# A change to a kernel

A Trainium2 kernel in raw Bass. Each change is traced through the code before it is run; then its result is given, and at the end why.

## The inputs

From the reference program:

~~~python
D_MODEL = 1024
BATCH = 1
SEQ = 512
DEPTH = 2
GRID_W = 64
CTX_LEN = 256
HEAD_DIM = 64
NA_HEADS = 8
NA_WIN_H = 8
NA_WIN_W = 16
GQA_Q_HEADS = 8
GQA_KV_HEADS = 2
GQA_REP = GQA_Q_HEADS // GQA_KV_HEADS
NA_WIDTH = NA_HEADS * HEAD_DIM
GQA_Q_WIDTH = GQA_Q_HEADS * HEAD_DIM
GQA_KV_WIDTH = GQA_KV_HEADS * HEAD_DIM
IN_SIZES = (NA_WIDTH, NA_WIDTH, NA_WIDTH, GQA_Q_WIDTH, GQA_KV_WIDTH, GQA_KV_WIDTH, D_MODEL, D_MODEL)
IN_COLS = sum(IN_SIZES)
IN_SPLITS = tuple(int(v) for v in np.cumsum(IN_SIZES)[:-1])
D_FF = -(-(8 * D_MODEL) // (3 * 256)) * 256
Q_BLOCK = 128
ROPE_THETA = 10000.0
EPS = 1e-6
SCALE = HEAD_DIM ** -0.5
DEPTH_2 = 1
CHUNK = 64
PLE_DIM = 256
D_MIX = D_MODEL
D_CONV = D_MIX // 2
D_LRU = D_MIX - D_CONV
CONV_HEADS = 8
LRU_HEADS = 8
LRU_HEAD_DIM = D_LRU // LRU_HEADS
CONV_WIDTH = 31
LRU_CONV_WIDTH = 4
LRU_C = 8.0
N_GROUPS = 4
EXPERTS_PER_GROUP = 8
N_EXPERTS = N_GROUPS * EXPERTS_PER_GROUP
TOP_K = 2
D_EXPERT = D_MODEL // 2
ROUTE_BLOCK = 128
def setup_inputs(seed=0):
    out = dict(first_inputs(seed))
    for name, value in second_inputs(seed + 1).items():
        if name != "x":
            out[name + "_2"] = value
    return out
def setup_inputs(seed=0):
    import zlib
    import numpy as np
    out = dict(_drawn_inputs(seed))
    spreads = {}
    factors = {'norm1': 4.526,
     'na_rpb': 4.149,
     'q_gain': 8.0,
     'k_gain': 8.0,
     'conv_dw_b_2': 2.967,
     'conv_ln_b_2': 3.854,
     'lru_b_r_2': 8.0,
     'lru_b_i_2': 13.361,
     'b_group_2': 4.986,
     'b_expert_2': 5.378,
     'g_ple_2': 7.754,
     'g_ple_proj_2': 2.884}
    for name, (base, spread) in spreads.items():
        noise = np.random.default_rng([zlib.crc32(name.encode()), seed]).standard_normal(out[name].shape)
        drawn = base * np.exp(spread * noise) if base else spread * noise
        out[name] = __import__('jax').numpy.asarray(drawn.astype(out[name].dtype))
    for name, factor in factors.items():
        out[name] = (out[name] * factor).astype(out[name].dtype)
    return out
~~~

## The kernel

This version passes the check below. Parts that the changes do not touch are left out, as marked.

~~~python
import concourse.bass as bass
from concourse import mybir
from contextlib import ExitStack
import numpy as np
P = 128
D = 1024
KD = D // P
NL, NC = 512, 256
T = NL + NC
LAYERS = 2
FF = 2816
KF = FF // P
HD = 64
GRID = 64
# ... lines 15 to 68 left out
CST = {"ident": 0, "ones": 128, "blk": 256, "rot": 384, "cos": 512, "sin": 1024, "namask": 1536, "iota": 1600,
       "tri": 1664, "one": 1792, "eidx": 1920, "fold": 1956}
NCST = 1956 + 2
def attention_units(l):
    return [(na, t, qb, half) for na in (True, False) for t in range(4)
            for qb in range(6 if l == 0 else 4) for half in range(2)]
TAPS, LTAPS = 31, 4
PE_CONV = (2, 3)
NG4, NE = 4, 32
CAP = 64
PAIRS = NE // 2
NR = NG4 + NE
def build(nc, stream, vecs, consts, xT, ctxT, rpb, experts, router, router_b, lru_w, w_ple, pT, w_gate, out):
    fp32 = mybir.dt.float32
    f32r = mybir.dt.float32r
    ALU = mybir.AluOpType
    ACT = mybir.ActivationFunctionType
    AX = mybir.AxisListType
    ds = bass.ds
    es = ExitStack()
    with es:
        def sb(name, shape):
            return es.enter_context(nc.sbuf_tensor(name, shape, fp32))
        def sem(name):
            return es.enter_context(nc.semaphore(name))
        rows = nc.dram_tensor("bias_rows", (LAYERS * 120, GRID, 128), fp32, kind="Internal").ap()
        rows_in = sem("bias_rows_copied")
        X = sb("X", [P, KD, T])
        def at(name, first, size, dtype=fp32):
            with ExitStack() as place:
                if first:
                    place.enter_context(nc.sbuf_tensor(f"below_{name}", [P, first], fp32))
                return place.enter_context(nc.sbuf_tensor(name, [P, size], dtype))
        B0 = 16384
        ring = at("ring", 0, RING * SLOT).rearrange("p (r n) -> p r n", n=SLOT)
        h_parts = at("h_parts", 4096, 2 * KD * T, f32r)
        B = at("first_block", B0, 26112)
        BR = at("half_slots", B0 + 22016, 4 * D, f32r)
        y_parts = at("y_parts", B0 + 9216, 2 * KD * T, f32r)
        g_parts = at("hidden_parts", B0 + 4608, 2 * KH * T, f32r)
# ... lines 109 to 114 stand in the diff
        total_i = nc.sbuf_tensor("total_i", [P, 1], mybir.dt.int32)
        total_i = es.enter_context(total_i)
        lam8 = sb("lam8", [P, 8, 4])
        vec = sb("vec", [P, NV])
        cst = sb("cst", [P, NCST])
        sc2 = sb("sc2", [P, KD, 32])
        mrow = sb("mod_rows", [P, 256])
        mod = sb("mod", [P, LAYERS * 48, 2])
        amod = sb("amod", [P, LAYERS * 2, KD, 2])
        inv = sb("inverse_sums", [P, 2, P])
        small = sb("small", [P, 4, 8])
        qg8 = sb("qg8", [P, LAYERS])
        epsc = sb("epsc", [P, 1])
        def view(t, at, *shape):
            n = int(np.prod(shape))
            ap = t[:, at:at + n]
            return ap.rearrange("p (a b) -> p a b", b=shape[-1]) if len(shape) == 2 else ap
        HS = [view(h_parts, i * KD * T, KD, T) for i in range(2)]
        SR = [view(BR, i * 2 * D, 2, D) for i in range(2)]
        KNA, Y = view(B, 0, 4, T), view(B, 3072, 8, T)
        QNA, QG = view(B, 3072, 4, T), view(B, 6144, 4, T)
        KG = view(B, 9216, 1, T)
        V = view(B, 9984, 6, 640)
        RAWH, SQH, NGH, CGH = (view(B, 13824 + i * 1536, 2, T) for i in range(4))
        PB = view(B, 13824, 3, T)
        PT = view(B, 13824 + 3 * T, 3, T)
        BIAS = view(B, 13824 + 6 * T, 4, 14 * GRID)
        YS2 = [view(y_parts, i * KD * T, KD, T) for i in range(2)]
        M = Y
        MS2 = YS2
        RAW, SQ, CG = view(B, 0, 2, T), view(B, 1536, 2, T), view(B, 3072, 2, T)
        NG = SQ
        TM = view(B, 4608, 4, T)
        GS = [view(g_parts, i * KH * T, KH, T) for i in range(2)]
        RAW2, NG2, CG2 = view(UW, 19968, 2, T), view(UW, 24576, 2, T), view(UW, 26112, 2, T)
        H = view(h_plain, 0, KD, T)
        ps = [es.enter_context(nc.psum_tensor(f"ps{i}", [P, 1024], fp32)) for i in range(4)]
        ident = cst[:, 0:128]
        onesm = cst[:, CST["ones"]:CST["ones"] + P]
# ... lines 154 to 179 left out
        h_sum = sem("h_even_tiles")
        h_hi, h_lop, h_lov = sem("h_upper"), sem("h_lower_even"), sem("h_lower_odd")
        y_hi, y_lo = sem("y_or_m_upper"), sem("y_or_m_lower")
        gs_hi, gs_lo = sem("hidden_upper"), sem("hidden_lower")
        v_t, v_k = sem("v_turned"), sem("v_kept")
        g_sq = sem("head_squares")
        g_ms = sem("head_mean_square")
        g_rt = sem("head_rooted")
        g_rr = sem("head_rstd")
        g_n = sem("head_normed")
        g_rot = sem("head_rotated")
        g_cos = sem("head_cos")
        g_sin = sem("head_sin")
        g_q = sem("head_roped")
        bias_in = [sem(f"bias_in{i}") for i in range(4)]
        bias_ok = sem("bias_ready")
        s_sc, s_m1, s_m2 = sem("scores_done"), sem("window_max"), sem("context_max")
        s_mx = sem("max_ready")
        s_exp, s_tr, s_pta, s_ptb = sem("exp_done"), sem("turned"), sem("turned_kept_a"), sem("turned_kept_b")
        s_pv, s_ri, s_dg, s_y = sem("pv_done"), sem("rowsum_inverse"), sem("inverse_diagonal"), sem("y_kept")
        mod_kept, mod_turned, sc_zero = sem("mod_rows_kept"), sem("mod_turned"), sem("c_zeroed")
        merged = sem("merged_ready")
        mod_sum = sem("mod_summed")
        small_q = sem("query_gain_ready")
        small_ok = sem("small_ready")
        xo = sem("x_out")
        UC = view(UW, 0, 4, TAPS - 1 + NL)
        XL = view(UW, 2176, 4, LTAPS - 1 + NL)
        GL = view(UW, 4240, 4, NL)
        CV = view(UW, 6288, 4, NL)
        XR = view(UW, 8336, 4, NL)
        LA = view(UW, 10384, 4, NL)
        LU = view(UW, 12432, 4, NL)
        LH = view(UW, 14480, 4, NL)
        TH = view(UW, 16528, 4, NL)
        WB = UW[:, 23040:24064].rearrange("p (g t n) -> p g t n", g=2, t=4)
        DG = UW[:, 21504:23040].rearrange("p (i n) -> p i n", n=P)
        NDG = 12
        MR = UW[:, 0:12 * SLOT].rearrange("p (q n) -> p q n", n=SLOT)
# ... lines 219 to 225 stand in the diff
        EB = view(UW, 8192, KD, NL)
# ... lines 227 to 232 stand in the diff
            if c < 3:
                at = 19968 + 4608 + c * D + k * P
                return UW[:, at:at + P]
            return H[:, k // 2, NL + (k % 2) * P:NL + (k % 2 + 1) * P]
        def htok_half(c, q):
            if c < 3:
                at = 19968 + 4608 + c * D + q * 4 * P
                return UW[:, at:at + 4 * P].rearrange("p (a b) -> p a b", a=2)
            return H[:, 2 * q:2 * q + 2, NL:NL + 2 * P]
        zeroed = sem("pads_zeroed")
        wb_in, wb_zero = sem("lru_weights_in"), sem("lru_weights_zeroed")
        chain = sem("vector_chain")
        lam_e, lam_a = sem("lambda_exp"), sem("lambda_abs")
        h2 = sem("plain_h_ready")
        conv_t = sem("conv_taps")
        conv_p, conv_k = sem("conv_products"), sem("conv_kept")
        diag, lconv = sem("diagonals"), sem("short_conv_ready")
        gpe, gact = sem("lru_gate_products"), sem("lru_gates_ready")
        lth, lexp, lm2, lsq = sem("lru_tanh"), sem("lru_decay"), sem("lru_square"), sem("lru_root")
        ylru, lnm, lnc, lns = sem("lru_branch_ready"), sem("ln_mean"), sem("ln_centred"), sem("ln_squares")
        lnv, lnr, lnn, yconv = sem("ln_variance"), sem("ln_rooted"), sem("ln_normed"), sem("conv_branch_ready")
        r_in, rl, re1, re2 = sem("router_in"), sem("route_logits"), sem("route_exp_in"), sem("route_exp")
        r_mask, r_pos, r_ok = sem("route_mask"), sem("route_positions"), sem("route_ready")
# ... lines 256 to 262 stand in the diff
        m_sc, m_add = sem("scattered"), sem("added_to_x")
        p_in, e_pe, e_k, e_sq, e_ms = sem("ple_in"), sem("e_products"), sem("e_kept"), sem("e_squares"), sem("e_mean")
        e_rt, e_ok = sem("e_rooted"), sem("e_ready")
        pg_pe, pg_a, pg_in = sem("ple_gate_product"), sem("ple_gate"), sem("ple_gate_loaded")
        m_eq, m_dec, r_lam = sem("places_found"), sem("places_lowered"), sem("lambda_ready")
        def rtile(at, a, b):
            return scr[:, at:at + a * b].rearrange("p (a b) -> p a b", b=b)
        rexp = [scr[:, 848:864], scr[:, 904:908]]
        block = es.enter_context(nc.Block())
        def pieces(nt):
            return [(a, min(a + 512, nt)) for a in range(0, nt, 512)]
        NGS = {n: NG if n < 5 else NG2 for n in range(9)}
        CGS = {n: CG if n < 5 else CG2 for n in range(9)}
        U0 = [0, len(attention_units(0))]
        def updating_step(n, m):
            if n % 2:
                return 2 * SLOT0[n // 2, "w_o"] + m
            return 2 * SLOT0[n // 2 - 1, "ffn_out1"] + 4 * (m // 2) + 2 + m % 2
        def raw_half(s):
            n = s // 2
            w = ring[:, n % RING, 0:CHUNKS[n] * 256].rearrange("p (k n) -> p k n", n=256)
            return w[:, :, (s % 2) * P:(s % 2 + 1) * P]
        def part(x, s):
            return SR[x][:, s % 2, 0:CHUNKS[s // 2] * P].rearrange("p (k n) -> p k n", n=P)
        def ev(who, s, per=0, i=0):
            if isinstance(i, int):
                return evacuated(who, s + per * i)
            return (evacuated(who, s + per) - evacuated(who, s)) * i + evacuated(who, s)
        @block.sync
        def _(sp):
            def load(n, i=0):
                m = n - RING
                if m >= 0 and SPLIT[2 * m]:
                    sp.wait_ge(lo_done, 8 * i + splits(2 * m + 1))
                elif m >= 0:
                    sp.wait_ge(steps, 8 * i + (2 * m + 2))
                k = CHUNKS[n]
                sp.dma_start(ring[:, n % RING, 0:k * 256],
                             stream[ds(4 * i + n, 1), :, 0:k * 256].rearrange("a p n -> p (a n)"))\
                  .then_inc(loaded[n % RING], 16)
            def load_phase(n0, count):
# ... lines 304 to 306 left out
                if rounds > 0:
                    with sp.Fori(1, 1 + rounds) as i:
# ... lines 309 to 330 left out
            sp.dma_start(scr[:, 5120:7168], w_ple).then_inc(p_in, 16)
            sp.dma_start(scr[:, 7168:8192], pT).then_inc(p_in, 16)
            sp.wait_ge(r_ok, 1)
            total = sp.value_load(total_i[0:1, 0:1], min_val=PAIRS, max_val=PAIRS * (NL // CAP))
            with sp.Fori(1, total) as i:
                j = i % PAIRS
                for q in range(12):
                    sp.wait_ge(m_steps, 12 * i + (q // 2 * 2 - 10))
                    sp.dma_start(MR[:, q, :], experts[ds(j, 1), q].rearrange("a p n -> p (a n)")).then_inc(m_load[q], 16)
            sp.wait_ge(m_steps, 12 * total)
# ... lines 341 to 347 left out
        def _(pe):
# ... lines 349 to 403 left out
            for l in range(LAYERS):
# ... lines 405 to 421 left out
                def turn_v(j, s):
# ... lines 423 to 428 left out
                    for c in range(6):
                        last = nc.tensor.transpose(ps[2][:, c * P:(c + 1) * P], RAWH[:, (j + 1) % 2, c * P:(c + 1) * P],
                                                   ident)
# ... lines 432 to 524 left out
                with pe.Fori(1, 4) as i:
# ... lines 526 to 531 left out
                for hf in range(2):
# ... lines 533 to 538 left out
                    with pe.Fori(0, (KH - 3) // 2) as i:
# ... lines 540 to 550 left out
                    with pe.Fori(1, 4) as i:
# ... lines 552 to 600 left out
                    wait_half(s)
                w = ring[:, (s // 2) % RING, :].rearrange("p (k n) -> p k n", n=256)
                for n, k in enumerate((4, 5, 6, 7, 0, 1, 2, 3)):
                    if j == 0 and k < 4:
                        pe.wait_ge(yconv, k + 1)
                    rhs = CV[:, k, :] if k < 4 else LH[:, k - 4, :]
                    last = nc.tensor.matmul(ps[s % 2][:, 0:NL], w[:, k, (s % 2) * P:(s % 2 + 1) * P], rhs,
                                            start=n == 0, stop=n == KD - 1)
                last.then_inc(steps, 1)
            spread_sum(6, NL)
            pe.wait_ge(r_in, 32)
            pe.wait_ge(lnr, 1)
            pe.wait_ge(h2, 16)
            for c in range(4):
                for k in range(KD):
                    last = nc.tensor.matmul(ps[3][:, c * 64:c * 64 + NR], H[:, k, c * P:(c + 1) * P], WR[:, k, :],
                                            start=k == 0, stop=k == KD - 1)
            last.then_inc(rl, 1)
            pe.wait_ge(rooted, 7)
            for c in range(3):
                if c < 2:
                    wait_half(2 * N_STREAM + c)
                for k in range(KD):
                    last = nc.tensor.transpose(ps[c][:, k * P:(k + 1) * P], H[:, k, c * P:(c + 1) * P], ident)
                last.then_inc(ht, 1)
            pe.wait_ge(htk_a, 1)
            pe.wait_ge(htk_v, 1)
            for k in range(KD):
                last = nc.tensor.transpose(ps[0][:, k * P:(k + 1) * P], H[:, k, 3 * P:4 * P], ident)
            last.then_inc(ht, 1)
            pe.wait_ge(r_mask, 1)
            for c in range(4):
                for b in range(c + 1):
                    nc.tensor.matmul(ps[3][:, c * 32:(c + 1) * 32], tri if b == c else ones1, SEL[:, b * 32:(b + 1) * 32],
                                     start=b == 0, stop=b == c)
            for b in range(4):
                last = nc.tensor.matmul(ps[3][:, 128:160], ones1, SEL[:, b * 32:(b + 1) * 32], start=b == 0, stop=b == 3)
            last.then_inc(r_pos, 1)
            pe.wait_ge(htk_a, 4)
# ... lines 640 to 656 stand in the diff
                    for kk in range(2):
                        q = 4 * w13 + 2 * kk
                        pe.wait_ge(m_load[q], 16 * i + 16)
                        pe.wait_ge(m_load[q + 1], 16 * i + 16)
                        for k in range(4):
                            for x in range(2):
                                w = MR[:, q + x, k * 512:(k + 1) * 512]
                                last = nc.tensor.matmul(ps[1][CAP * x:CAP * x + CAP, 512 * w13:512 * w13 + 512],
# ... lines 665 to 670 stand in the diff
                last.then_inc(m_gt, 1)
                pe.wait_ge(m_gk, i + 1)
                for kk in range(2):
                    q = 8 + 2 * kk
                    pe.wait_ge(m_load[q], 16 * i + 16)
                    pe.wait_ge(m_load[q + 1], 16 * i + 16)
                    for k in range(2):
                        for n in range(2):
                            for x in range(2):
                                w = MR[:, q + x, k * D + 512 * n:k * D + 512 * n + 512]
                                last = nc.tensor.matmul(ps[2][CAP * x:CAP * x + CAP, 512 * n:512 * n + 512],
# ... lines 682 to 694 stand in the diff
                if m >= 2:
                    pe.wait_ge(e_sq, m - 1)
                for k in range(2):
                    last = nc.tensor.matmul(ps[m % 2][:, 0:NL], WP[:, k, m * P:(m + 1) * P], PTT[:, k, :],
                                            start=k == 0, stop=k == 1)
                last.then_inc(e_pe, 1)
            spread_sum(7, NL)
            for m in range(KD):
                pe.wait_ge(e_sq, m + 1)
                last = nc.tensor.matmul(ps[3][:, 0:NL], onesm, EQ[:, m, :], start=m == 0, stop=m == KD - 1)
            last.then_inc(e_ms, 1)
            for m in range(KD):
                if m % 2 == 0:
                    pe.wait_ge(pg_in, 64)
                if m >= 2:
                    pe.wait_ge(pg_a, m - 1)
                w = MR[:, m // 2, :].rearrange("p (k n) -> p k n", n=256)
                for k in range(KD):
                    if m == 0:
                        pe.wait_ge(h2, 17 + k)
                    last = nc.tensor.matmul(ps[m % 2][:, 0:NL], w[:, k, (m % 2) * P:(m % 2 + 1) * P], H[:, k, 0:NL],
                                            start=k == 0, stop=k == KD - 1)
                last.then_inc(pg_pe, 1)
            spread_sum(8, NL)
        @block.scalar
        def _(act):
            act.dma_start(vec[:, :], vecs).then_inc(inputs, 16)
            act.dma_start(cst[:, :], consts).then_inc(inputs, 16)
            for k in range(KD):
                act.dma_start(X[:, k, 0:NL], xT[k * P:(k + 1) * P, :]).then_inc(x_loaded, 16)
                act.dma_start(X[:, k, NL:T], ctxT[k * P:(k + 1) * P, :]).then_inc(x_loaded, 16)
            act.wait_ge(inputs, 32)
            act.wait_ge(sc_zero, 1)
            act.activation(sc2[:, :, 0:2], vcol("c2", 0, 16).rearrange("p (k n) -> p k n", n=2), ACT.Silu)\
               .then_inc(silu_done, 1)
            def keep_mod(n):
                act.wait_ge(steps, 2 * n + 2)
                act.activation(mrow[:, :], ps[3][:, 512:768], ACT.Copy).then_inc(mod_kept, 1)
            def squares(n, nt, tiles=range(KD)):
# ... lines 734 to 748 left out
            def upper_h(l, which, nt):
                n = 2 * l + which
                for k in range(KD):
# ... lines 752 to 758 left out
                    if k % 2 == 0:
                        last.then_inc(h_sum, 1)
                        act.wait_ge(h_sum, 4 * n + k // 2 + 1)
                        last = act.activation(HS[0][:, k, 0:nt], TM[:, k % 4, 0:nt], ACT.Copy)
                    last.then_inc(h_hi, 1)
            def upper(s, per=0, i=0):
# ... lines 765 to 768 left out
                act.activation(part(0, s), raw_half(s), ACT.Copy).then_inc(hi_done, 1)
            act.wait_ge(small_ok, 1)
            squares(0, T)
            for l in range(LAYERS):
# ... lines 773 to 781 left out
                def keep_head(t):
# ... lines 783 to 788 left out
                    act.activation(RAWH[:, t % 2, 0:nt], ps[s % 2][:, 0:nt], ACT.Copy).then_inc(evac["A"], 1)
# ... lines 790 to 796 left out
                def keep_v_features(j, s):
# ... lines 798 to 804 left out
                    act.activation(RAWH[:, (j + 1) % 2, 0:T], ps[s % 2][:, 0:T], ACT.Copy).then_inc(evac["A"], 1)
                def keep_v(j):
                    at = 512 if j == 0 else (j - 1) * P
                    act.wait_ge(v_t, 5 * l + j + 1)
                    act.activation(V[:, :, at:at + P], ps[2][:, 0:T].rearrange("p (c n) -> p c n", n=P), ACT.Copy)\
# ... lines 810 to 817 left out
                for j in range(4):
                    step_done(s + j)
                    act.activation(KNA[:, j, :], ps[(s + j) % 2][:, 0:T], ACT.Copy).then_inc(evac["A"], 1)
# ... lines 821 to 823 left out
                for j in range(4):
                    step_done(s + j)
                    act.activation(QNA[:, j, 0:ntq], ps[(s + j) % 2][:, 0:ntq], ACT.Copy, scale=QSCALE)\
# ... lines 827 to 839 left out
                for i in range(NU + 4):
                    if 2 <= i < NU + 2:
# ... lines 842 to 844 left out
                        if units[i - 2][2] < 4:
                            act.wait_ge(s_tr, 2 * u + 1)
                            act.activation(PT[:, u % 3, 0:512], ps[2][:, 0:512], ACT.Copy).then_inc(s_pta, 1)
                        else:
                            act.wait_ge(s_tr, 2 * u + 2)
                            act.activation(small[:, 3, 7:8], epsc[:, 0:1], ACT.Copy).then_inc(s_pta, 1)
                    if i < NU:
# ... lines 852 to 856 left out
                        act.activation(PB[:, u % 3, c0:T], ps[i % 2][:, c0:T], ACT.Exp, bias=small[:, 0, u % 8:u % 8 + 1],
                                       accum_out=small[:, 1, u % 8:u % 8 + 1]).then_inc(s_exp, 1)
# ... lines 859 to 861 left out
                    if i >= 4 and i % 2 == 0:
# ... lines 863 to 865 left out
                        act.activation(Y[:, (0 if na else 4) + t, qb * P:(qb + 1) * P],
                                       ps[3][:, P * (w % 2):P * (w % 2) + P], ACT.Copy).then_inc(s_y, 1)
# ... lines 868 to 872 left out
                for k in range(KD):
                    act.activation(YS2[0][:, k, 0:nt], Y[:, k, 0:nt], ACT.Copy).then_inc(y_hi, 1)
# ... lines 875 to 888 left out
                with act.Fori(1, 4) as i:
                    gates(i)
                act.wait_ge(steps, 2 * SLOT0[l, "w_o"])
                for k in range(KD):
                    act.wait_ge(merged, 8 * l + k + 1)
                    act.activation(MS2[0][:, k, 0:nt], M[:, k, 0:nt], ACT.Copy).then_inc(y_hi, 1)
# ... lines 895 to 899 left out
                for hf in range(2):
                    s0 = 2 * SLOT0[l, f"ffn_in{hf}"]
                    done = (2 * l + hf) * KH
                    def hidden(j0, j1, i=0):
                        for j in range(j0, j1):
# ... lines 905 to 916 left out
                            act.activation(dst, src, ACT.Copy).then_inc(gs_hi, 1)
                    hidden(0, 3)
                    with act.Fori(0, (KH - 3) // 2) as i:
# ... lines 920 to 941 left out
            for t in range(4):
                s = s0 + 8 + t
                act.wait_ge(steps, s + 1)
                act.activation(XL[:, t, LTAPS - 1:LTAPS - 1 + NL], ps[s % 2][:, 0:NL], ACT.Copy).then_inc(evac["A"], 1)
            for t in range(4):
                s = s0 + 12 + t
                act.wait_ge(steps, s + 1)
                act.activation(GL[:, t, :], ps[s % 2][:, 0:NL], ACT.Gelu_apprx_tanh).then_inc(evac["A"], 1)
            for j in range(8):
                t, g = j // 2, j % 2
                act.wait_ge(gpe, j + 1)
                act.activation((LA, LU)[g][:, t, :], ps[2 + (j % 4) // 2][:, 512 * (j % 2):512 * (j % 2) + 512],
                               ACT.Sigmoid, bias=vcol(("b_r", "b_i")[g], t)).then_inc(gact, 1)
            act.wait_ge(r_lam, 1)
            for t in range(4):
                act.wait_ge(gact, 2 * t + 1)
                act.activation(TH[:, t, :], LA[:, t, :], ACT.Tanh, scale=lam8[:, 6, t:t + 1]).then_inc(lth, 1)
            for t in range(4):
                act.wait_ge(lth, t + 1)
                act.activation(LA[:, t, :], LA[:, t, :], ACT.Exp, scale=lam8[:, 7, t:t + 1]).then_inc(lexp, 1)
            for n, t in enumerate(PE_CONV):
                act.wait_ge(conv_p, TAPS * (n + 1))
                act.activation(CV[:, t, :], ps[n][:, 0:NL], ACT.Identity, bias=vcol("conv_b", t)).then_inc(conv_k, 1)
            for t in range(4):
                act.wait_ge(lm2, t + 1)
                act.activation(TH[:, t, :], TH[:, t, :], ACT.Sqrt).then_inc(lsq, 1)
            for t in range(4):
                act.wait_ge(lnc, t + 1)
                act.wait_ge(ylru, t + 1)
                act.activation(TH[:, t, :], CV[:, t, :], ACT.Square).then_inc(lns, 1)
            act.wait_ge(lnv, 1)
            act.activation(RAW2[:, 0, 0:NL], ps[3][:, 0:NL], ACT.Sqrt, bias=epsc[:, 0:1], scale=2.0).then_inc(lnr, 1)
            for t in range(4):
                act.wait_ge(lnn, t + 1)
                act.activation(CV[:, t, :], CV[:, t, :], ACT.Silu, scale=vcol("ln_g", t), bias=vcol("ln_b", t))\
                   .then_inc(yconv, 1)
            squares(6, NL)
            root(6, NL)
            for c in range(4):
                if c == 3:
                    for n in range(2):
                        act.wait_ge(re1, n + 1)
                        act.activation(rexp[n], rexp[n], ACT.Exp).then_inc(re2, 1)
                act.wait_ge(ht, c + 1)
                act.activation(htok_half(c, 0), ps[c % 3][:, 0:512].rearrange("p (a b) -> p a b", a=2), ACT.Copy)\
# ... lines 987 to 1003 stand in the diff
                act.wait_ge(e_pe, m + 1)
                act.activation(EB[:, m, :], ps[m % 2][:, 0:NL], ACT.Copy).then_inc(e_k, 1)
                act.activation(EQ[:, m, :], ps[m % 2][:, 0:NL], ACT.Square).then_inc(e_sq, 1)
            root(7, NL)
            act.wait_ge(e_ms, 1)
            act.activation(RE, ps[3][:, 0:NL], ACT.Sqrt, bias=epsc[:, 0:1]).then_inc(e_rt, 1)
            for m in range(KD):
                act.wait_ge(pg_pe, m + 1)
                if m >= 2:
                    act.wait_ge(x_upd, 8 + m - 1)
                act.activation(PG[:, m % 2, :], ps[m % 2][:, 0:NL], ACT.Sigmoid).then_inc(pg_a, 1)
            squares(8, NL)
            root(8, NL)
        @block.gpsimd
        def _(pool):
            def sum_squares(n, nt, tiles=range(KD)):
                total, sq = NGS[n], CGS[n]
                for m in tiles:
                    pool.wait_ge(squared, 8 * n + m + 1)
                    if m == 0:
                        nc.gpsimd.tensor_copy(total[:, 0, 0:nt], sq[:, 0, 0:nt]).then_inc(summed, 1)
                    else:
                        pool.wait_ge(summed, 8 * n + m)
                        nc.gpsimd.tensor_tensor(total[:, 0, 0:nt], total[:, 0, 0:nt], sq[:, m % 2, 0:nt], ALU.add)\
                            .then_inc(summed, 1)
            def lower(s, per=0, i=0):
                if not is_split(s):
                    return
                pool.wait_ge(hi_done, per * i + splits(s))
                nc.gpsimd.tensor_tensor(part(1, s), raw_half(s), part(0, s).bitcast(fp32), ALU.subtract)\
                    .then_inc(lo_done, 1)
            def lower_h(n, nt):
                for k in range(0, KD, 2):
                    pool.wait_ge(h_hi, 8 * n + k + 1)
                    nc.gpsimd.tensor_tensor(HS[1][:, k, 0:nt], TM[:, k % 4, 0:nt], HS[0][:, k, 0:nt].bitcast(fp32),
                                            ALU.subtract).then_inc(h_lop, 1)
            nc.gpsimd.memset(sc2[:, :, :], 0.0).then_inc(sc_zero, 1)
            nc.gpsimd.memset(epsc[:, :], EPS).then_inc(small_ok, 1)
            sum_squares(0, T)
# ... lines 1043 to 1063 left out
            for l in range(LAYERS):
# ... lines 1065 to 1094 left out
                with pool.Fori(0, 4) as i:
# ... lines 1096 to 1101 left out
                for hf in range(2):
                    s0 = 2 * SLOT0[l, f"ffn_in{hf}"]
                    with pool.Fori(0, KH // 2) as i:
# ... lines 1105 to 1129 left out
            for c in range(TAPS * len(PE_CONV)):
# ... lines 1131 to 1133 left out
                nc.gpsimd.tensor_scalar(DG[:, c % NDG, :], ident, vcol("conv_w", 4 * d + t), None, ALU.mult)\
# ... lines 1135 to 1138 left out
        def _(dve):
# ... lines 1140 to 1143 left out
            def times_rstd(n, nt):
# ... lines 1145 to 1149 left out
                def lower_h(k):
                    dve.wait_ge(h_hi, 8 * n + k + 1)
                    for kind, a, b in kinds():
                        last = nc.vector.scalar_tensor_tensor(out=HS[1][:, k, a:b], in0=TM[:, k % 4, a:b],
                                                              scalar=mod[:, 48 * l + 24 * which + k, kind:kind + 1],
                                                              in1=HS[0][:, k, a:b].bitcast(fp32), op0=ALU.add,
                                                              op1=ALU.subtract)
# ... lines 1157 to 1192 left out
            for l in range(LAYERS):
# ... lines 1194 to 1225 left out
                for i in range(NU + 4):
                    if i < NU:
# ... lines 1228 to 1231 left out
                        if na and qb < 4:
                            h = 2 * t + half
                            dve.wait_ge(bias_ok, 8 * l + h + 1)
                            at = (6 - 2 * qb) * GRID
                            nc.vector.tensor_tensor(ps[i % 2][:, 0:512], ps[i % 2][:, 0:512],
                                                    BIAS[:, h % 4, at:at + 512], ALU.add).then_inc(s_m1, 1)
# ... lines 1238 to 1241 left out
                    if 1 <= i < NU + 1:
# ... lines 1243 to 1249 left out
                        nc.vector.tensor_scalar(inv[:, u % 2, :], ident, small[:, 2, c:c + 1], None, ALU.mult)\
# ... lines 1251 to 1265 left out
                def lower_y(parts, src, first):
                    for k in range(KD):
                        dve.wait_ge(y_hi, first + k + 1)
                        nc.vector.tensor_tensor(parts[1][:, k, 0:nt], src[:, k, 0:nt], parts[0][:, k, 0:nt].bitcast(fp32),
                                                ALU.subtract).then_inc(y_lo, 1)
# ... lines 1271 to 1288 left out
                with dve.Fori(1, 4) as i:
# ... lines 1290 to 1303 left out
                for hf in range(2):
                    s0 = 2 * SLOT0[l, f"ffn_in{hf}"]
                    done = (2 * l + hf) * KH
                    def hidden(j0, j1, i=0):
                        for j in range(j0, j1):
# ... lines 1309 to 1319 left out
                            nc.vector.tensor_tensor(dst, g, hi.bitcast(fp32), ALU.subtract).then_inc(gs_lo, 1)
                    hidden(0, 3)
                    with dve.Fori(0, (KH - 3) // 2) as i:
# ... lines 1323 to 1425 left out
            col4 = [scr[:, 880 + 4 * i:884 + 4 * i] for i in range(8)]
            gmax, gbest, gsum, m1, b1, m2, dif, den = col4
            def hottest(hot, vals, eq, cand, top, best, n):
# ... lines 1429 to 1431 left out
                link(nc.vector.scalar_tensor_tensor(out=cand, in0=eq, scalar=100.0, in1=idx, op0=ALU.mult,
                                                    op1=ALU.subtract))
# ... lines 1434 to 1441 left out
            nc.vector.tensor_tensor(GSH, g4, over(gmax, NG4), ALU.subtract).then_inc(re1, 1)
# ... lines 1443 to 1448 left out
            hottest(OH2, EM, EQU, CAND, m2, b1, NE)
            mask = r3(SEL[:, 0:128], NE)
            nc.vector.tensor_tensor(mask, OH1, OH2, ALU.add).then_inc(r_mask, 1)
            nc.vector.tensor_tensor(dif, m2, m1, ALU.subtract).then_inc(re1, 1)
            for c in range(4):
                dve.wait_ge(ht, c + 1)
                nc.vector.tensor_copy(htok_half(c, 1), ps[c % 3][:, 512:1024].rearrange("p (a b) -> p a b", a=2))\
                    .then_inc(htk_v, 1)
            dve.wait_ge(re2, 2)
            link(nc.vector.tensor_reduce(gsum, GSH, AX.X, ALU.add))
            link(nc.vector.tensor_scalar(den, dif, 1.0, None, ALU.add))
            link(nc.vector.tensor_tensor(gsum, gsum, den, ALU.mult))
            link(nc.vector.reciprocal(m1, gsum))
            link(nc.vector.tensor_tensor(m2, m1, dif, ALU.mult))
            link(nc.vector.tensor_tensor(OH1, OH1, over(m1, NE), ALU.mult))
            link(nc.vector.tensor_tensor(OH2, OH2, over(m2, NE), ALU.mult))
            link(nc.vector.tensor_tensor(gate[:, :, :], OH1, OH2, ALU.add))
            dve.wait_ge(r_pos, 1)
            link(nc.vector.scalar_tensor_tensor(out=pos[:, :, :], in0=r3(ps[3][:, 0:128], NE), scalar=1.0, in1=mask,
                                                op0=ALU.add, op1=ALU.mult))
            link(nc.vector.tensor_scalar(pos[:, :, :], pos[:, :, :], -1.0, None, ALU.add))
            cnt = scr[:, 912:944]
            link(nc.vector.tensor_copy(cnt, ps[3][:, 128:160]))
            link(nc.vector.tensor_reduce(gmax[:, 0:1], cnt, AX.X, ALU.max))
            passes = scr[:, 944:952]
            link(nc.vector.tensor_scalar(passes, cst[:, CST["iota"]:CST["iota"] + 8], float(CAP), None, ALU.mult))
            link(nc.vector.tensor_tensor(passes, passes, gmax[:, 0:1].to_broadcast([P, 8]), ALU.is_lt))
            link(nc.vector.tensor_reduce(gmax[:, 1:2], passes, AX.X, ALU.add))
            link(nc.vector.tensor_scalar(gmax[:, 2:3], gmax[:, 1:2], float(PAIRS), None, ALU.mult))
            nc.vector.tensor_copy(total_i[:, :], gmax[:, 2:3]).then_inc(r_ok, 1)
            dve.wait_ge(r_ok, 1)
            total = dve.value_load(total_i[0:1, 0:1], min_val=PAIRS, max_val=PAIRS * (NL // CAP))
            iota = cst[:, CST["iota"]:CST["iota"] + CAP]
            sel4 = SEL.rearrange("p (c x n) -> p c x n", c=4, x=2)
            selg4 = SELG.rearrange("p (c x n) -> p c x n", c=4, x=2)
            shape4 = [P, 4, 2, CAP]
            def select(j, first=False):
                two = pos[:, :, ds(2 * j, 2)] if not first else pos[:, :, 0:2]
                wts = gate[:, :, ds(2 * j, 2)] if not first else gate[:, :, 0:2]
# ... lines 1488 to 1514 stand in the diff
            link(nc.vector.reciprocal(RE, RE))
            dve.wait_ge(e_k, 8)
            for m in range(KD):
                nc.vector.scalar_tensor_tensor(out=EB[:, m, :], in0=EB[:, m, :], scalar=vcol("g_proj", m), in1=RE,
                                               op0=ALU.mult, op1=ALU.mult).then_inc(e_ok, 1)
            for m in range(KD):
                dve.wait_ge(pg_a, m + 1)
                dve.wait_ge(e_ok, m + 1)
                link(nc.vector.tensor_tensor(PG[:, m % 2, :], PG[:, m % 2, :], EB[:, m, :], ALU.mult))
                nc.vector.tensor_tensor(X[:, m, 0:NL], X[:, m, 0:NL], PG[:, m % 2, :], ALU.add).then_inc(x_upd, 1)
            rstd(8, NL)
            for k in range(KD):
                nc.vector.scalar_tensor_tensor(out=X[:, k, 0:NL], in0=X[:, k, 0:NL], scalar=vcol("g_final", k),
                                               in1=NGS[8][:, 1, 0:NL], op0=ALU.mult, op1=ALU.mult).then_inc(x_upd, 1)
def slots(w):
    k, n = w.shape
    return w.reshape(k // P, P, n // 256, 256).transpose(2, 1, 0, 3).reshape(n // 256, P, -1)
def lay_out(x):
    f = np.float32
    z = np.zeros((N_STREAM, P, SLOT), f)
    def put(l, name, blocks):
        n = SLOT0[l, name]
        for b in blocks:
            z[n:n + b.shape[0], :, :b.shape[2]] = b
            n += b.shape[0]
    for l in range(LAYERS):
        wm, w = x["w_mod"][l], x["w_in"][l]
        if l == 0:
            put(0, "mod_head", [slots(wm[:, :2048])])
            put(0, "mod_rest", [slots(wm[:, 2048:]), slots(x["w_mod"][1][:, :2048])])
        else:
            put(1, "mod_rest", [slots(wm[:, 2048:])])
        naq, nak, nav, gq, gk, gv, ga, gb = np.split(w, np.cumsum([512, 512, 512, 512, 128, 128, 1024]), axis=1)
        order = [h for t in range(4) for h in (t, t + 4)]
        gq = gq.reshape(D, 8, HD)[:, order].reshape(D, 512)
        put(l, "gq", [slots(gq)])
        put(l, "gkv", [slots(np.concatenate([gk, gv], axis=1))])
        put(l, "nak", [slots(nak)])
# ... lines 1553 to 1585 left out
    def chunks(w, rows, per):
        w = w.reshape(PAIRS, 2, rows // P // per, per, P, -1).transpose(0, 2, 1, 4, 3, 5)
        return w.reshape(PAIRS, -1, P, SLOT)
# ... lines 1589 to 1639 left out
~~~

## The check

Each version is built for the chip and then run in the instruction-level simulator with its race detector on. The run must end, and the outputs must be finite and agree with the reference within bounds. A version can fail by a data race, a semaphore race, a deadlock, NaN or inf, wrong values, a read of memory that it has not written, or a refusal by the build. The simulator fills memory that was never written with NaN and refuses most reads of bytes that still belong to an earlier tile. The race detector takes semaphore waits and drains, with what follows from them, as order. Queue order serves between TensorE's matmuls and transposes, except in the row-tile case below; on another engine it does not order a compute instruction's write after an earlier compute instruction's read, whatever the distance. It also counts as data races, when nothing orders them, two engines on one PSUM bank and 32-partition quadrant, reads included; two matmuls from different row tiles of one tiling mode into one bank and quadrant; and two Pool instructions in which different Q7 cores both read or both write the same 16 partitions, the cores being counted from each operand's start partition. A wait on an engine's compute instruction covers its earlier compute instructions. Most reads of SBUF or PSUM bytes last written under another tensor's name are refused, padding included.

## Change 1, to the kernel above

~~~diff
--- before.py
+++ after.py
@@ -109,6 +109,7 @@
         scr = at("scratch", 0, 8192)
         h_plain = at("h_plain", 8192, KD * T)
         UW = at("second_block", 14336, 28160)
+        m_parts = at("expert_parts", 8192, KD * T, f32r)
         es.enter_context(nc.sbuf_tensor("common_memory", [P, 42496], fp32))
         gate = sb("gate", [P, 4, NE])
         pos = sb("pos", [P, 4, NE])
@@ -219,7 +220,9 @@
         XG = view(scr, 0, KD, 2 * CAP)
         SEL, SELG, SELT, GH = (scr[:, 1024 + 512 * i:1536 + 512 * i] for i in range(4))
         GT = view(scr, 3072, 4, 2 * CAP)
-        YS = scr[:, 4096:5120]
+        mp = m_parts.rearrange("p (a b) -> p a b", b=T)
+        PICK = mp[:, 0, 0:NL]
+        YP = [mp[:, 2 + 2 * i:4 + 2 * i, 0:NL] for i in range(2)]
         WP = view(scr, 5120, 2, D)
         PTT = view(scr, 7168, 2, NL)
         SGM = UW[:, 27648:28160]
@@ -227,6 +230,7 @@
         EQ = view(UW, 14336, KD, NL)
         PG = view(UW, 12288, 2, NL)
         RE = UW[:, 13312:13824]
+        wslot = sb("wslot", [P, 1])
         WR = sb("wr", [P, KD, NR])
         rb = sb("rb", [P, NR])
         def htok(c, k):
@@ -256,7 +260,8 @@
         ht, htk_a, htk_v = sem("tokens_turned"), sem("tokens_kept_a"), sem("tokens_kept_v")
         m_load = [sem(f"expert_slot{q}_loaded") for q in range(12)]
         m_steps = sem("expert_slots_used")
-        m_sel, m_selt, m_seltk = sem("selection_ready"), sem("selection_turned"), sem("selection_kept")
+        m_sel, m_selt = sem("selection_ready"), sem("selection_turned")
+        m_w, m_pick = sem("slot_weights_ready"), sem("picks_ready")
         m_xg, m_xga, m_xgv = sem("tokens_gathered"), sem("gathered_kept_a"), sem("gathered_kept_v")
         m_act, m_g, m_gt, m_gk = sem("expert_silu"), sem("expert_hidden"), sem("hidden_turned"), sem("hidden_kept")
         m_ysa, m_ysv = sem("expert_out_kept_a"), sem("expert_out_kept_v")
@@ -640,17 +645,20 @@
             pe.wait_ge(htk_v, 4)
             pe.wait_ge(r_ok, 1)
             total = pe.value_load(total_i[0:1, 0:1], min_val=PAIRS, max_val=PAIRS * (NL // CAP))
-            with pe.Fori(0, total) as i:
-                pe.wait_ge(m_sel, i + 1)
-                for c in range(4):
-                    last = nc.tensor.transpose(ps[3][:, c * P:(c + 1) * P], SELG[:, c * P:(c + 1) * P], ident)
-                last.then_inc(m_selt, 1)
-                pe.wait_ge(m_add, 8 * i + 1)
+            def gather():
                 for k in range(KD):
                     for c in range(4):
                         last = nc.tensor.matmul(ps[0][:, k * P:(k + 1) * P], htok(c, k), SEL[:, c * P:(c + 1) * P],
                                                 start=c == 0, stop=c == 3)
                 last.then_inc(m_xg, 1)
+            def turn_selection():
+                for c in range(4):
+                    last = nc.tensor.transpose(ps[3][:, c * P:(c + 1) * P], SELG[:, c * P:(c + 1) * P], ident)
+                last.then_inc(m_selt, 1)
+            pe.wait_ge(m_sel, 1)
+            gather()
+            turn_selection()
+            with pe.Fori(0, total) as i:
                 pe.wait_ge(m_xga, i + 1)
                 pe.wait_ge(m_xgv, i + 1)
                 for w13 in range(2):
@@ -665,6 +673,9 @@
                                                         XG[:, 4 * kk + k, x * CAP:(x + 1) * CAP], w,
                                                         start=kk == 0 and k == 0, stop=kk == 1 and k == 3)
                         last.then_inc(m_steps, 2)
+                pe.wait_ge(m_sel, i + 2)
+                pe.wait_ge(m_add, 8 * i + 1)
+                gather()
                 pe.wait_ge(m_g, i + 1)
                 for k in range(4):
                     last = nc.tensor.transpose(ps[3][:, 512 + k * P:640 + k * P], GH[:, k * P:(k + 1) * P], ident)
@@ -682,13 +693,19 @@
                                                         GT[:, 2 * kk + k, x * CAP:(x + 1) * CAP], w,
                                                         start=kk == 0 and k == 0, stop=kk == 1 and k == 1)
                     last.then_inc(m_steps, 2)
-                pe.wait_ge(m_seltk, i + 1)
+                pe.wait_ge(m_w, i + 1)
+                pe.wait_ge(m_pick, i + 1)
+                turn_selection()
+                pe.wait_ge(m_xga, i + 2)
+                pe.wait_ge(m_xgv, i + 2)
+                pe.wait_ge(m_ysv, i + 1)
                 for m in range(KD):
-                    pe.wait_ge((m_ysa, m_ysv)[m // 4], i + 1)
                     if m >= 2:
                         pe.wait_ge(m_add, 8 * i + m)
-                    nc.tensor.matmul(ps[0][:, 512 * (m % 2):512 * (m % 2) + 512], YS[:, m * P:(m + 1) * P], SELT,
-                                     start=True, stop=True).then_inc(m_sc, 1)
+                    for x in range(2):
+                        last = nc.tensor.matmul(ps[0][:, 512 * (m % 2):512 * (m % 2) + 512],
+                                                YP[x][:, m // 4, (m % 4) * P:(m % 4 + 1) * P], PICK, start=x == 0, stop=x == 1)
+                    last.then_inc(m_sc, 1)
             pe.wait_ge(p_in, 32)
             pe.wait_ge(m_add, 8 * total + 1)
             for m in range(KD):
@@ -987,17 +1004,26 @@
                    .then_inc(htk_a, 1)
             act.wait_ge(r_ok, 1)
             total = act.value_load(total_i[0:1, 0:1], min_val=PAIRS, max_val=PAIRS * (NL // CAP))
+            def gathered(n):
+                act.wait_ge(m_xg, n)
+                act.activation(scr[:, 0:512], ps[0][:, 0:512], ACT.Copy).then_inc(m_xga, 1)
+            def slot_weights(n):
+                act.wait_ge(m_selt, n)
+                act.activation(SELT, ps[3][:, 0:512], ACT.Copy, accum_out=wslot[:, 0:1]).then_inc(m_w, 1)
+            gathered(1)
+            slot_weights(1)
             with act.Fori(0, total) as i:
-                act.wait_ge(m_selt, i + 1)
-                act.activation(SELT, ps[3][:, 0:512], ACT.Copy).then_inc(m_seltk, 1)
-                act.wait_ge(m_xg, i + 1)
-                act.activation(scr[:, 0:512], ps[0][:, 0:512], ACT.Copy).then_inc(m_xga, 1)
                 act.wait_ge(m_steps, 12 * i + 4)
                 act.activation(SGM, ps[1][:, 0:512], ACT.Silu).then_inc(m_act, 1)
+                gathered(i + 2)
                 act.wait_ge(m_gt, i + 1)
                 act.activation(scr[:, 3072:3584], ps[3][:, 512:1024], ACT.Copy).then_inc(m_gk, 1)
+                act.wait_ge(m_w, i + 1)
                 act.wait_ge(m_steps, 12 * i + 12)
-                act.activation(YS[:, 0:512], ps[2][:, 0:512], ACT.Copy).then_inc(m_ysa, 1)
+                act.activation(YP[0], ps[2][:, :].rearrange("p (a b) -> p a b", a=2), ACT.Copy, scale=wslot[:, 0:1])\
+                   .then_inc(m_ysa, 1)
+                act.wait_ge(m_ysv, i + 1)
+                slot_weights(i + 2)
             act.wait_ge(m_add, 8 * total + 1)
             squares(7, NL)
             for m in range(KD):
@@ -1488,27 +1514,40 @@
                 nc.vector.tensor_tensor(sel4, iota[:, None, None, :].to_broadcast(shape4),
                                         two[:, :, :, None].to_broadcast(shape4), ALU.is_equal).then_inc(m_eq, 1)
                 return two, wts
+            def picks(n):
+                dve.wait_ge(m_selt, n)
+                nc.vector.tensor_scalar(PICK, ps[3][:, 0:512], 0.0, None, ALU.is_gt).then_inc(m_pick, 1)
+            def gathered(n):
+                dve.wait_ge(m_xg, n)
+                nc.vector.tensor_copy(scr[:, 512:1024], ps[0][:, 512:1024]).then_inc(m_xgv, 1)
             two, wts = select(0, True)
             dve.wait_ge(m_eq, 1)
             nc.vector.tensor_tensor(selg4, sel4, wts[:, :, :, None].to_broadcast(shape4), ALU.mult).then_inc(m_sel, 1)
             nc.vector.tensor_scalar(two, two, -float(CAP), None, ALU.add).then_inc(m_add, 1)
-            with dve.Fori(0, total) as i:
-                dve.wait_ge(m_xg, i + 1)
-                nc.vector.tensor_copy(scr[:, 512:1024], ps[0][:, 512:1024]).then_inc(m_xgv, 1)
-                dve.wait_ge(m_selt, i + 1)
-                two, wts = select((i + 1) % PAIRS)
-                dve.wait_ge(m_eq, i + 2)
+            def select_next(n):
+                dve.wait_ge(m_selt, n)
+                two, wts = select(n % PAIRS)
+                dve.wait_ge(m_eq, n + 1)
                 nc.vector.tensor_tensor(selg4, sel4, wts[:, :, :, None].to_broadcast(shape4), ALU.mult).then_inc(m_sel, 1)
                 nc.vector.tensor_scalar(two, two, -float(CAP), None, ALU.add).then_inc(m_dec, 1)
+            gathered(1)
+            picks(1)
+            select_next(1)
+            with dve.Fori(0, total) as i:
                 dve.wait_ge(m_act, i + 1)
                 dve.wait_ge(m_steps, 12 * i + 8)
                 nc.vector.tensor_tensor(GH, ps[1][:, 512:1024], SGM, ALU.mult).then_inc(m_g, 1)
-                dve.wait_ge(m_steps, 12 * i + 12)
-                nc.vector.tensor_copy(YS[:, 512:1024], ps[2][:, 512:1024]).then_inc(m_ysv, 1)
+                gathered(i + 2)
+                dve.wait_ge(m_ysa, i + 1)
+                nc.vector.scalar_tensor_tensor(out=YP[1], in0=ps[2][:, :].rearrange("p (a b) -> p a b", a=2),
+                                               scalar=wslot[:, 0:1], in1=YP[0].bitcast(fp32), op0=ALU.mult,
+                                               op1=ALU.subtract).then_inc(m_ysv, 1)
                 for m in range(KD):
                     dve.wait_ge(m_sc, 8 * i + (m + 1))
                     nc.vector.tensor_tensor(X[:, m, 0:NL], ps[0][:, 512 * (m % 2):512 * (m % 2) + 512], X[:, m, 0:NL],
                                             ALU.add).then_inc(m_add, 1)
+                picks(i + 2)
+                select_next(i + 2)
             dve.wait_ge(m_add, 8 * total + 1)
             plain_norm(7, "g_ple")
             dve.wait_ge(e_rt, 1)
~~~

### Trace

1. Hunks in order.
 - `m_parts`: f32r name over words 8192 to 14336, the bytes of `h_plain`.
 - `YS` (scr 4096:5120) goes; `PICK` is row 0 of `mp`, `YP[0]` rows 2-3 and `YP[1]` rows 4-5, columns 0:512 only.
 - `wslot` [P,1] is new.
 - Semaphore `m_seltk` goes; `m_w`, `m_pick` come.
 - PE: `gather` and `turn_selection` get a prologue call and move ahead by one trip; the scatter becomes two f32r matmuls per m.
 - ACT: `gathered(n)`, `slot_weights(n)`, scaled write of `YP[0]`.
 - DVE: `picks(n)`, `gathered(n)`, `select_next(n)`, write of `YP[1]`.

2. Does `m_parts` trample live data of `H`? `htok(3, k)` reads `H[:, k // 2, NL + ...]`, columns 512:768 of rows 0 to 3, under `h_plain`. `PICK` and `YP` stop at column 512 of their rows. Before the loop, `H[:, :, 0:NL]` is last read by the transposes `H[:, k, c * P:(c + 1) * P]` for c = 0..2 and `H[:, k, 3 * P:4 * P]`, which raise `ht`. The first write, `picks(1)`, waits `m_selt` 1, a later PE instruction, and matmuls complete in program order. After the loop `plain_norm(7, "g_ple")` follows `m_add` 8·total+1; its body is left out. No overlap appears in the printed lines.

3. Are the new values right? `SELG` has columns (c, x, n), so the transposes give row (x, n), column token: 128 slots by 512 tokens. Each slot holds at most one token of its expert in a pass, so `accum_out` over 512 columns is that slot's weight. The gate weights come from exponentials and reciprocals, hence are positive, and `is_gt 0.0` gives the 0/1 pick. `YP[0]` is the f32r upper part of w·y, and `YP[1]` is w·y minus that part, so hi plus lo times PICK scatters the weighted output. An empty slot has weight 0. The arithmetic holds.

4. Are the operands legal? `scalar_tensor_tensor` has `in0` in PSUM, `in1` in SBUF and a scalar in SBUF: one PSUM tensor input. `PICK` and both `YP` are f32r. Each scatter output is 512 fp32, one bank of `ps[0]`. `YP[x][:, m // 4, (m % 4) * P:...]` covers 1024 columns over m = 0..7. Legal on these points.

5. Can the semaphores lock? Trip 0: PE needs `m_xga`, `m_xgv` 1 (prologue), then after w1/w3 `m_sel` 2 (from `select_next(1)`, needing `m_selt` 1) and `m_add` 1 (DVE prologue). Then `m_g` 1, from DVE after `m_act` 1 and `m_steps` 8. ACT takes Silu, then `gathered(2)`, then `m_gt` 1. PE then needs `m_gk` 1, `m_w` 1 and `m_pick` 1, turns the selection (`m_selt` 2), and waits `m_xga`, `m_xgv` 2 and `m_ysv` 1. DVE has `m_ysa` 1 from ACT. The scatter for m = 2 waits `m_add` 2, supplied by the first add on top of the prologue's 1. Middle trip i: `m_add` 8i+1 is met by 1 + 8i. Last trip i = total-1: `m_sel` total+1 comes from `select_next(total)`, and `picks(total+1)` needs `m_selt` total+1, which that trip's turn gives. No cycle.

6. Are the SBUF and `ps[0]` buffers reused safely?
 - `SEL` is rewritten by `select_next(i+2)` after `m_selt` i+2, which follows gather i+2.
 - `XG` is rewritten by `gathered(i+2)` after `m_xg` i+2, which PE issues behind the w1/w3 matmuls.
 - `PICK` is rewritten after DVE has waited `m_sc` 8i+8.
 - `YP[0]` is rewritten after the next trip's `m_steps` 12i+24, behind the scatter matmuls.
 - `wslot` is rewritten after `act.wait_ge(m_ysv, i + 1)`, and ACT's own read of it follows `act.wait_ge(m_w, i + 1)`.
 - `ps[0]` is gathered anew after `m_add` 8i+1 and scattered into after `m_xga`, `m_xgv` i+2; ACT reads columns 0:512 and DVE 512:1024, different banks.
 All closed by waits.

7. `ps[2]`: ACT now reads both banks, and DVE reads both too. `dve.wait_ge(m_ysa, i + 1)` stands before the DVE read, so the two are in order; PE's next write to `ps[2]` is behind `m_ysv`.

8. `ps[3]` columns 0:512: one 2 KiB bank, all four quadrants. The readers are now two.
 - ACT: `act.wait_ge(m_selt, n)` then `act.activation(SELT, ps[3][:, 0:512], ...)`, raising `m_w`.
 - DVE: `dve.wait_ge(m_selt, n)` then `nc.vector.tensor_scalar(PICK, ps[3][:, 0:512], 0.0, None, ALU.is_gt)`, raising `m_pick`.
 Does anything order one after the other? For n = 1, ACT runs `gathered(1)` then `slot_weights(1)`, with waits `m_xg` 1 and `m_selt` 1. DVE runs `gathered(1)` then `picks(1)`, with the same two waits. DVE waits on no `m_w` or `m_xga` there; ACT waits on no `m_pick` or `m_xgv`. Only PE waits on both `m_w` and `m_pick`, later, before overwriting the bank. In the old code DVE did not read this bank in the loop.

9. Is the repeat in the loop ordered? In trip i ACT calls `slot_weights(i + 2)` after `m_ysv` i+1. DVE calls `picks(i + 2)` after its eight adds, whose `m_sc` waits depend on PE waits for `m_xga`, `m_xgv`, `m_ysv` and `m_add`, none of which covers the ACT read of `ps[3]`. So every later pair is unordered as well; in practice the adds may delay DVE, but no semaphore says so.

10. Do two reads matter? The Trainium skill's PSUM page states that ScalarE and VectorE on one bank and quadrant collide, reads against reads included, with mostly wrong data on chip. The check counts it as a data race as well.

11. Weighing: aliasing, arithmetic, operands and semaphore counts close. The one open fault is the unordered ACT and DVE read of the first bank of `ps[3]`, met at n = 1 in the prologue, released by the same `m_selt` count, and present on every schedule as a missing order. The expected result is a data race on PSUM, before any later symptom.

Verdict before the run: it fails with a data race (chance of passing: 4 in 100).

### Result

The version failed with a data race.

~~~text
PsumBankConflict: PSUM bank conflict (core 0): Activation READ(ps3) and the earlier DVE READ(ps3) both use PSUM bank 6, partitions 0-31, and nothing orders them: the earlier instruction is DVE instruction #1318 and engine Activation is only synchronized with DVE instructions through #1315.
Prior Instruction I-18018 : DVE TensorScalarPtr wait:S[selection_turned]>=1 out=[dt.float32r@expert_parts_set:[[6144, 128], [1, 512]]] in=[dt.float32@ps3_set:[[1024, 128], [1, 512]], 0] op0=AluOpType.is_gt reverse0=False op1=AluOpType.bypass reverse1=False apply_transpose=False is_tensor_scalar_addr=False is_scalar_tensor_tensor=False is_tensor_tensor_scan=False negate_second_output=False  update:S[picks_ready]++1
Current Instruction I-13835 : ACT Activation wait:S[selection_turned]>=1 out=[dt.float32@scratch_set+2048:[[8192, 128], [1, 512]], dt.float32@wslot_set:[[1, 128], [1, 1]]] in=[dt.float32@ps3_set:[[1024, 128], [1, 512]], 0, 1, 0] func=ActivationFunctionType.Copy  update:S[slot_weights_ready]++1
~~~

## Trying a fix

Step 8 found it: DVE instruction #1318, `picks(1)`, and ACT's `slot_weights(1)` read bank 6 of `ps3`; Activation is synchronized only through #1315. The repair must order every pair. Making ACT wait on `m_pick` also covers the last pick for PE's later `ps[3]` writes.

~~~diff
--- before.py
+++ after.py
@@ -1010,4 +1010,5 @@
             def slot_weights(n):
                 act.wait_ge(m_selt, n)
+                act.wait_ge(m_pick, n)
                 act.activation(SELT, ps[3][:, 0:512], ACT.Copy, accum_out=wslot[:, 0:1]).then_inc(m_w, 1)
             gathered(1)
~~~

Each ACT read now follows the DVE read of the same count. No cycle appears: `picks(i + 2)` needs only `m_ysv`, the adds and `m_selt`, none of which needs `slot_weights(i + 2)`. After the loop PE waits on `e_sq`, behind ACT's last wait, so the final pick is covered too. Remaining risk lies in left-out code that reuses `ps[3]` or `H`, and in f32r values not yet reached by a run. Chance of passing: 87 in 100.

The patched version passed the check.

The pass confirms that `act.wait_ge(m_pick, n)` orders the pair at every count and brings no deadlock; not run on a chip. It cures the fault. What it gives up is overlap: `slot_weights(i + 2)` and the ACT work behind it now wait for the eight adds and the pick. A wait for `m_w` in `picks` would also order the pair, but on the printed lines `e_sq` would not then cover the last pick.

## Why change 1 failed

The Trainium skill's PSUM page gives the rule: two engines may not use one bank and 32-partition quadrant at once, reads included. Before the change ACT alone read this bank in the loop; DVE's earlier reads of it come before `r_ok`, for which ACT waits.

A chip would be exposed too: that page reports the error and mostly wrong data for ScalarE and VectorE reads that overlap.

The trace in hindsight. The forecast was right, and step 8 decided it. Step 9 extends it correctly to the loop; the failing run stopped at n = 1, so it did not reach the later pairs.

Neither step looks past the loop, where the last pick also has to come before PE's writes of `ps[3][:, 0:NL]`. No printed wait of PE covers that pick in the failed version, so step 11's "The one open fault" does not hold on the printed lines; the body of `spread_sum` is left out. Step 2 left the body of `plain_norm` open. The patched version keeps the overlay, the semaphore counts and the scatter arithmetic, so its pass settles the doubts of steps 2 to 6 for the simulator only.

To carry over. When a change gives a PSUM bank and 32-partition quadrant a second reader on another engine, check that one reader waits for the other, directly or through a chain of waits, since a shared wait on the producer does not order the two and overlapping reads collide.
